# A change to a kernel

A Trainium2 kernel in raw Bass. Each change is traced through the code before it is run; then its result is given, and at the end why.

## The inputs

From the reference program:

~~~python
D_MODEL = 2048
BATCH = 1
SEQ = 1024
DEPTH = 1
D_MIX = D_MODEL
D_HGRN = D_MIX // 2
D_GLA = D_MIX - D_HGRN
HGRN_DK = 128
HGRN_HEADS = D_HGRN // HGRN_DK
HGRN_DV = D_HGRN // HGRN_HEADS
GLA_HEADS = 4
GLA_DK_TOTAL = D_GLA // 2
GLA_DK = GLA_DK_TOTAL // GLA_HEADS
GLA_DV = D_GLA // GLA_HEADS
GLA_GATE_RANK = 16
GLA_GATE_TAU = 16.0
PLE_DIM = 256
CHUNK = 64
EPS = 1e-6
IN_SPLITS = [D_HGRN, D_HGRN, D_HGRN, D_HGRN,
             GLA_DK_TOTAL, GLA_DK_TOTAL, D_GLA, D_GLA,
             GLA_GATE_RANK]
D_IN = sum(IN_SPLITS)
kernel_name = "hgrn2_gla_parallel_heads_ple"
_drawn_inputs = setup_inputs
def setup_inputs(seed: int = 0) -> dict:
    key = jax.random.key(seed)
    ks = jax.random.split(key, 16)
    f32 = jnp.float32
    nrm = lambda k, shape, s: (jax.random.normal(k, shape, f32) * s)
    gain = lambda k, shape: 1.0 + 0.02 * jax.random.normal(k, shape, f32)
    return {
        "x": jax.random.normal(ks[0], (BATCH, SEQ, D_MODEL), f32),
        "p": jax.random.normal(ks[1], (DEPTH, BATCH, SEQ, PLE_DIM), f32),
        "norm_mix_w": gain(ks[2], (DEPTH, D_MODEL)),
        "w_in": nrm(ks[3], (DEPTH, D_MODEL, D_IN), D_MODEL ** -0.5),
        "hgrn_lb": nrm(ks[4], (DEPTH + 1, D_HGRN), 0.1),
        "gla_gate_w2": nrm(ks[5], (DEPTH, GLA_GATE_RANK, GLA_DK_TOTAL), GLA_GATE_RANK ** -0.5),
        "gla_gate_b": nrm(ks[6], (DEPTH, GLA_DK_TOTAL), 0.01),
        "hgrn_norm_w": gain(ks[7], (DEPTH, D_HGRN)),
        "gla_norm_w": gain(ks[8], (DEPTH, D_GLA)),
        "w_out": nrm(ks[9], (DEPTH, D_MIX, D_MODEL), D_MIX ** -0.5),
        "ple_proj": nrm(ks[10], (DEPTH, PLE_DIM, D_MODEL), PLE_DIM ** -0.5),
        "ple_norm_w": gain(ks[11], (DEPTH, D_MODEL)),
        "ple_gate_norm_w": gain(ks[12], (DEPTH, D_MODEL)),
        "ple_gate_w": nrm(ks[13], (DEPTH, D_MODEL, D_MODEL), D_MODEL ** -0.5),
        "ple_gate_b": nrm(ks[14], (DEPTH, D_MODEL), 0.01),
        "final_norm_w": gain(ks[15], (D_MODEL,)),
    }
def setup_inputs(seed=0):
    import zlib
    import numpy as np
    out = dict(_drawn_inputs(seed))
    spreads = {}
    factors = {'norm_mix_w': 3.28,
     'hgrn_lb': 8.0,
     'gla_gate_b': 30.002,
     'hgrn_norm_w': 86.989,
     'gla_norm_w': 91.462,
     'ple_norm_w': 200.0,
     'ple_gate_norm_w': 64.0,
     'ple_gate_b': 200.0,
     'final_norm_w': 20.712}
    for name, (base, spread) in spreads.items():
        noise = np.random.default_rng([zlib.crc32(name.encode()), seed]).standard_normal(out[name].shape)
        drawn = base * np.exp(spread * noise) if base else spread * noise
        out[name] = __import__('jax').numpy.asarray(drawn.astype(out[name].dtype))
    for name, factor in factors.items():
        out[name] = (out[name] * factor).astype(out[name].dtype)
    return out
~~~

## The kernel

This version passes the check below. Parts that the changes do not touch are left out, as marked.

~~~python
from contextlib import ExitStack
import numpy as np
import concourse.bass as bass
from concourse import mybir
F32 = mybir.dt.float32
F32R = mybir.dt.float32r
U8 = mybir.dt.uint8
ALU = mybir.AluOpType
ACT = mybir.ActivationFunctionType
AX = mybir.AxisListType
P = 128
SEQ, D = 1024, 2048
KT = D // P
HALVES = 2
TH = SEQ // HALVES
# ... lines 16 to 18 left out
NH, NG = 8, 4
# ... lines 20 to 27 left out
TOKEN_TILES = 6
# ... lines 29 to 63 left out
def tile_free(pair):
    return pair + 2
def slab_columns():
# ... lines 67 to 69 left out
    gv = gk + NG * P
    gz = gv + D_H
# ... lines 72 to 74 left out
    for m in range(NG):
        cols += [gv + 2 * m * P, gv + (2 * m + 1) * P, gk + m * P, gq + m * P,
# ... lines 77 to 80 left out
class Steps:
    def __init__(self, eng, sem, spacer):
        self.eng, self.sem, self.n, self.spacer = eng, sem, 0, spacer
    def mark(self, ins):
        ins.then_inc(self.sem, 1)
        self.n += 1
    def wait(self):
        if self.n:
            self.eng.wait_ge(self.sem, self.n)
    def space(self):
        self.wait()
# ... lines 92 to 98 left out
def build(nc, x_feat, p, slabs, w_glr, w2, vec, lb_rows, masks, restart, ident_d, out, e_scratch, y_scratch, w_sums, t_sums):
    with ExitStack() as ctx:
        def sb(name, shape, dt=F32):
            return ctx.enter_context(nc.sbuf_tensor(name, shape, dt))
        def sem(name):
            return ctx.enter_context(nc.semaphore(name))
# ... lines 105 to 138 left out
        t1, t2 = unit(17), unit(18)
# ... lines 140 to 171 left out
        g_t, g_m = unit(20), unit(21)
# ... lines 173 to 186 left out
        gv_now = sb("gv_now", [P, 2, 4])
# ... lines 188 to 197 left out
        N_TOK = TOKEN_TILES
        f_var, f_tok, f_tmp = small[:, 40:44], small[:, 44:48], small[:, 48:52]
        PART = TH // 2
        z_g, z_m, z_1, z_2 = glr_t, x_lv2[:, :], state_g[:, TH:2 * TH], r_e0[:, :]
# ... lines 202 to 204 left out
        def tokens(part):
            return slice(part * PART, (part + 1) * PART)
        def tok_block(c):
            pair = (tr_ps, acc[0])[c // 2][:, c % 2 * 2 * P:(c % 2 + 1) * 2 * P]
            return (lv_ps + so_ps)[c][:, :], pair
        ROWS_X, ROWS_E, ROWS_H, ROWS_F = (1, 2), (3, 4), (5, 6), (7, 8)
        rows_ps = {1: lv_ps[0], 2: lv_ps[1], 3: so_ps[0], 4: so_ps[1], 5: lv_ps[0], 6: lv_ps[1], 7: tr_ps, 8: ms_ps}
        const_loaded, glrw_loaded = sem("const_loaded"), sem("glrw_loaded")
        const_ready = sem("const_ready")
        lb_arg, lb_exp = sem("lb_arg"), sem("lb_exp")
        first_loaded = sem("first_loaded")
        x_loaded = [sem(f"x_loaded{i}") for i in range(4)]
        x_even = sem("x_even")
        x_squared, x_added, xn_ready = sem("x_squared"), sem("x_added"), sem("xn_ready")
        raw_loaded = [sem("raw_loaded0"), sem("raw_loaded1")]
        w_hi_ready, w_lo_ready = sem("w_hi_ready"), sem("w_lo_ready")
        act_hi_ready, act_lo_ready = sem("act_hi_ready"), sem("act_lo_ready")
        glr_ready, glrt_ready, glrw_hi = sem("glr_ready"), sem("glrt_ready"), sem("glrw_hi")
        glrt_copied, glr_spread, glrt_hi = sem("glrt_copied"), sem("glr_spread"), sem("glrt_hi")
        spread_ready, w2_loaded = sem("spread_ready"), sem("w2_loaded")
        glrw_ready = sem("glrw_ready")
        act_free = sem("act_free")
        xt_used, u3_ready = sem("xt_used"), sem("u3_ready")
# ... lines 228 to 234 stand in the diff
        f_ready, g_ready = sem("f_ready"), sem("g_ready")
        logit_ready = sem("logit_ready")
        hv_ready = sem("hv_ready")
        vtr_ready, v_ready = sem("vtr_ready"), sem("v_ready")
        kt_arg, kt_exp, kt_ready = sem("kt_arg"), sem("kt_exp"), sem("kt_ready")
        qb_exp, qb_ready, elast_ready = sem("qb_exp"), sem("qb_ready"), sem("elast_ready")
        qk_ready, dgps_ready, dg_ready = sem("qk_ready"), sem("dgps_ready"), sem("dg_ready")
        kttr_ready, ktpos_ready = sem("kttr_ready"), sem("ktpos_ready")
        su_ready, s_ready = sem("su_ready"), sem("s_ready")
        lv_arg, lv_exp, lv_in = sem("lv_arg"), sem("lv_exp"), sem("lv_in")
        lv_ready, masked = sem("lv_ready"), sem("masked")
        o_ready, o_copied, oss_ready = sem("o_ready"), sem("o_copied"), sem("oss_ready")
        ovar_ready, oy0_ready, on_ready = sem("ovar_ready"), sem("oy0_ready"), sem("on_ready")
        ontr_ready, y_ready = sem("ontr_ready"), sem("y_ready")
        y_stored = sem("y_stored")
        y_loaded = [sem(f"y_loaded{i}") for i in range(4)]
        p_loaded = [sem("p_loaded0"), sem("p_loaded1")]
        p_hi, p_lo = sem("p_hi"), sem("p_lo")
        e_stored = [sem(f"e_stored{i}") for i in range(len(e_buf))]
        e_again = [sem(f"e_again{i}") for i in range(len(e_back))]
        e_squared, e_added = sem("e_squared"), sem("e_added")
        e_loaded = [sem("e_loaded0"), sem("e_loaded1")]
        e_used = sem("e_used")
        rows_ready, rvar_ready, ry0_ready = sem("rows_ready"), sem("rvar_ready"), sem("ry0_ready")
        xb_loaded = [sem("xb_loaded0"), sem("xb_loaded1")]
        h_sq, h_added = sem("h_sq"), sem("h_added")
        g2_sq, g2_sum, g2_ready = sem("g2_sq"), sem("g2_sum"), sem("g2_ready")
        f_scaled, out_stored = sem("f_scaled"), sem("out_stored")
# ... lines 263 to 269 stand in the diff
            return h * 3 * HEADS + i
        def sig_no(h, i):
            return h * (3 * NH + 2 * NG) + i
        def gate_sp(h, c):
            return c + (HALVES * 3 * HEADS + h * KT)
        def gate_sig(h, c):
            return c + (HALVES * (3 * NH + 2 * NG) + h * KT)
        FILLS_AT = {n: [] for n in range(OUT_SLABS)}
        for k in range(HK):
            FILLS_AT[(5, 5, 5, 5, 6, 6, 7, 7)[k]].append((10, k))
            for a in (11, 12, 13, 14):
                FILLS_AT[4 * (a - 9) + k // 2].append((a, k))
            FILLS_AT[24 + k // 2].append((4, k))
        E_AT = {n: range(4 * (n - 8), 4 * (n - 8) + 4) for n in range(8, 16)}
        OUT_PAIR = t_of(S_OUT) // 2
        WIDE = 8
        out_banks = [acc[0], acc[1], tr_ps, ms_ps]
        out_free = [acc_free[0], acc_free[1], sem("tr_free"), sem("ms_free")]
        def out_place(n, j):
# ... lines 289 to 293 left out
        def out_done(n):
            return tile_free(out_turn(n))
        def gate_pair(h, i):
            return i + (OUT_PAIR + WIDE + (OUT_SLABS - WIDE) // 2 + h * KT // 2)
# ... lines 298 to 316 left out
        def _(sp):
# ... lines 318 to 359 left out
            for t in range(E_TILES):
                sp.wait_ge(acc_free[t % 2], tile_free(t // 2))
# ... lines 362 to 458 left out
            for part in range(2):
                for u, (n0, n1) in enumerate(((0, 4), (4, N_TOK))):
                    sp.wait_ge(tok_scaled, part * NC_ + 2 * u + 2)
                    sp.dma_start(out[1, n0:n1, :, tokens(part)].rearrange("k p n -> p k n"), work[:, n0:n1, tokens(part)]
                                 ).then_inc(out_stored, 16)
                for n in range(N_TOK, KT, 2):
                    sp.wait_ge(f_scaled, KT + part * (KT - N_TOK) + (n + 2 - N_TOK))
                    sp.dma_start(out[1, n:n + 2, :, tokens(part)].rearrange("k p n -> p k n"), work[:, n:n + 2, tokens(part)]
                                 ).then_inc(out_stored, 16)
            sp.wait_ge(out_stored, (KT + 2 * (2 + (KT - N_TOK) // 2)) * 16)
        @block.gpsimd
        def _(pool):
            for s, credit in ((w_lo_ready, 2), (acc_ready, 2), (acc_free[0], 1), (acc_free[1], 1), (out_free[2], 1), (out_free[3], 1),
# ... lines 472 to 482 left out
            def add_to(dst, src):
                return g.dma_start(dst, src, accum_op=ALU.add, max_dma_last_dim=4096)
# ... lines 485 to 553 left out
        def _(pe):
# ... lines 555 to 558 left out
            def slab(g, par, pair, hooks=None, fill=None, frees=False, turned=False):
                hooks = hooks or {}
                pe.wait_ge(acc_free[par], pair + 1)
# ... lines 562 to 603 left out
            def v_transpose(R, nb, h, pair):
                pe.wait_ge(glrt_ready, h + 1)
                pe.wait_ge(acc_free[nb - 1], tile_free(pair))
# ... lines 607 to 722 left out
            for t in range(E_TILES):
                es, e, h = t // KT, t % KT // 2, t % 2
                pe.wait_ge(acc_free[h], t // 2 + 1)
# ... lines 726 to 753 left out
            def g_pair(h, i, hooks=({}, {}), fill=None, frees=False):
                for par in range(2):
                    g = s_gate(h) + par
                    slab(i * 2 + g, par, gate_pair(h, i), hooks[par],
# ... lines 758 to 773 left out
            slab(g - 1, 0, gate_pair(1, 7))
            pe.wait_ge(acc_free[1], gate_pair(1, 7) + 1)
            for part in range(2):
                for k in range(KT):
# ... lines 778 to 781 left out
                    last = passes(z_ps[part], w_hi[1][:, k // 8, cols], w_lo[1][:, k // 8, cols],
                                  act_hi[:, k, tokens(part)], act_lo[:, k, tokens(part)], k == 0, k == KT - 1)
                last.then_inc(acc_ready, 1)
            def row_products(part):
                pe.wait_ge(g2_ready, 2 * KT - 1)
                pe.wait_ge(z_sq, part + 1)
                for u in range(2):
                    toks = slice((2 * part + u) * C, (2 * part + u + 1) * C)
                    nc.tensor.matmul(z_rows[part][:, u:u + 1], g_sum[1][:, toks], ones[:, 0:1], start=True, stop=True)
                    last = nc.tensor.matmul(z_rows[part][:, 2 + u:3 + u], z_1[:, toks], ones[:, 0:1], start=True, stop=True)
                last.then_inc(rows_ready, 1)
            def by_token(part):
                pe.wait_ge(g2_ready, KT + N_TOK)
                if part:
                    pe.wait_ge(acc_free[0], tile_free(gate_pair(1, 7)))
                for c in range(2 * part, 2 * part + 2):
                    for n in range(N_TOK):
                        to = tok_block(c)[n // 4][:, n % 4 * P:(n % 4 + 1) * P]
                        last = nc.tensor.transpose(to, tile(1, n)[:, c * C:(c + 1) * C], ident[:, :])
                last.then_inc(tok_ready, 1)
            def factors(part):
                pe.wait_ge(diag_ready, part + 1)
                pe.wait_ge(z_arg, part + 1)
                for u in range(2):
                    c = 2 * part + u
                    last = nc.tensor.matmul(z_ps[part][:, u * C:(u + 1) * C], ones[:, :], f_diag[:, c * C:(c + 1) * C], start=True, stop=True)
                last.then_inc(fbc_ready, 1)
            row_products(0)
            by_token(0)
            factors(0)
            row_products(1)
            by_token(1)
            factors(1)
        @block.scalar
        def _(act):
            st = Steps(act, act_steps, lambda: nc.scalar.copy(act_dummy[:, :], vecs[:, 0:1]))
            A = nc.scalar.activation
            act.preload_act_table_set("natural_log_exp_and_others")
            def split_weights(g, par, js=(0, 1), gate=False):
                if not isinstance(g, int):
                    act.wait_ge(acc_ready, tile_done(t_of(g - 2)) + (OUT_SLABS if gate else 0))
                elif g >= 4:
                    act.wait_ge(acc_ready, slab_done(g - 2))
                elif g >= 2:
                    act.wait_ge(acc_ready, tile_done((g - 2) * KT + KT - 1))
                for j in js:
                    act.wait_ge(raw_loaded[j], g * 16 + 16)
                    nc.scalar.copy(w_hi[par][:, j, :], w_raw[j][:, :]).then_inc(w_hi_ready, 1)
            def softplus(no, src, ready_sem, ready_val, bias=None):
                act.wait_ge(ready_sem, ready_val)
                act.wait_ge(ls_ready, no + 1)
                st.mark(A(t1, src, ACT.Abs) if bias is None else A(t1, src, ACT.Abs, bias=bias))
                st.wait()
                st.mark(A(t1, t1, ACT.Exp, scale=-1.0))
                st.wait()
                A(t1, t1, ACT.Ln, bias=1.0).then_inc(sp_ready, 1)
            def sigmoid(no):
                act.wait_ge(ls_ready, no + 2)
                A(t2, t2, ACT.Exp).then_inc(sig_ready, 1)
            def row_rsqrt(no, dst, tmp):
                act.wait_ge(rvar_ready, no)
                st.mark(A(tmp, rows_ps[no][:, :], ACT.Ln))
                st.wait()
                A(dst, tmp, ACT.Exp, scale=-0.5).then_inc(ry0_ready, 1)
            def fill_high(a, k):
# ... lines 847 to 876 left out
                place, src, scale = act_place(a, k), fill_src(a, k), fill_scale(a, k)
                if scale is None:
                    nc.scalar.copy(act_hi[:, place, :], src).then_inc(act_hi_ready, 1)
                else:
                    A(act_hi[:, place, :], src, ACT.Copy, scale=scale).then_inc(act_hi_ready, 1)
            def x1_square(k):
                act.wait_ge(x_added, k + KT)
                A(x1_sq, feat[:, bass.ds(k, 1), :].rearrange("p o n -> p (o n)"), ACT.Square).then_inc(x_squared, 1)
            def rec_decays(R):
                act.wait_ge(kt_arg, R + 1)
                A(kt, kt, ACT.Exp).then_inc(kt_exp, 1)
                A(qb, b_t, ACT.Exp).then_inc(qb_exp, 1)
                A(e_last.rearrange("p (b c) -> p b c", b=2), chunk_last(b_t, 0), ACT.Exp).then_inc(elast_ready, 1)
            def rec_level(R, l):
                act.wait_ge(lv_arg, R * LEVELS + (l + 1))
                A(x_lv[l % 3], x_lv[l % 3], ACT.Exp).then_inc(lv_exp, 1)
# ... lines 893 to 897 left out
            def v_copy_feat(t, par, vb):
                act.wait_ge(acc_ready, tile_done(t))
                A(v_feat[:, vb * TH:(vb + 1) * TH], acc[par][:, :], ACT.Copy).then_inc(acc_free[par], 1)
# ... lines 901 to 906 left out
            def o_rsqrt(R):
                act.wait_ge(ovar_ready, R + 1)
                st.mark(A(o_tmp, o_var, ACT.Ln))
                st.wait()
                A(o_r, o_tmp, ACT.Exp, scale=-0.5).then_inc(oy0_ready, 1)
            def o_squares(R, nb):
                act.wait_ge(o_copied, R + 2)
                for c in range(NC_):
                    ins = A(junk[:, c * nb * P:(c + 1) * nb * P], on_pos[:, c * nb * P:(c + 1) * nb * P],
# ... lines 916 to 918 left out
            def f_gate(h, n):
                softplus(n * 3 + sp_no(h, 0), acc[1][:, :], acc_ready, tile_done(n * SLABS_H + t_of(s_in(h) + 1)))
                sigmoid(n * 3 + sp_no(h, 0))
                act.wait_ge(f_ready, h * NH + (n + 1))
                A(t2, t2, ACT.Ln).then_inc(g_ready, 1)
# ... lines 924 to 929 left out
            def hgrn_iteration(h, n, first=False):
# ... lines 931 to 945 left out
                softplus(sg - 1, acc[1][:, :], acc_ready, tile_done(t_of(s - 1)))
                if first:
                    k_copy(R)
                    sigmoid(sg - 1)
                else:
                    sigmoid(sg - 1)
# ... lines 952 to 970 left out
                softplus(sg + 1, acc[0][:, :], acc_ready, tile_done(t_of(s + 2)))
                sigmoid(sg + 1)
# ... lines 973 to 975 left out
            def gla_iteration(h, m, rec_nb, fill=None):
# ... lines 977 to 983 left out
                softplus(sg - 1, acc[1][:, :], acc_ready, tile_done(t_of(s - 1)))
                sigmoid(sg - 1)
# ... lines 986 to 999 left out
                softplus(sg, ms_ps[:, :], logit_ready, h * NG + (m + 1), bias=hv_now[:, 0:1])
# ... lines 1001 to 1005 left out
                softplus(sg + 1, acc[0][:, :], acc_ready, tile_done(t_of(s + 4)))
                sigmoid(sg + 1)
# ... lines 1008 to 1026 left out
            for t in range(E_TILES):
# ... lines 1028 to 1031 left out
                nc.scalar.copy(e_buf[u], acc[t % 2][:, :]).then_inc(acc_free[t % 2], 1)
                if 3 <= t <= 10:
# ... lines 1034 to 1037 left out
                    A(x_sq[k % 8], feat[:, k, :], ACT.Square).then_inc(x_squared, 1)
# ... lines 1039 to 1055 left out
            A(lb_t[:, :, :], lb_t[:, :, :], ACT.Exp).then_inc(lb_exp, 1)
# ... lines 1057 to 1066 left out
            softplus(sp_no(0, 1), acc[0][:, :], acc_ready, tile_done(t_of(base + 2)))
            sigmoid(sp_no(0, 1))
# ... lines 1069 to 1086 left out
            def out_square(n, j):
# ... lines 1088 to 1092 left out
                A(t1, tile(h, c), ACT.Square).then_inc(h_sq, 1)
# ... lines 1094 to 1105 left out
            def e_square(j):
                buf = e_back[j % len(e_back)]
                act.wait_ge(e_again[j % len(e_back)], j // len(e_back) * 16 + 16)
                A(buf, buf, ACT.Square).then_inc(e_squared, 1)
# ... lines 1110 to 1118 left out
            softplus(sp_no(2, -1), acc[1][:, :], acc_ready, tile_done(t_of(S_OUT - 1)))
            sigmoid(sp_no(2, -1))
# ... lines 1121 to 1150 left out
                for j in E_AT.get(n, ()):
                    e_square(j)
                if n == 21:
                    row_rsqrt(ROWS_E[0], r_e[0], e_sum[0])
                if n == 25:
                    row_rsqrt(ROWS_E[1], r_e[1], e_sum[1])
                if n == 27:
                    row_rsqrt(ROWS_H[0], r_h[0], h_sum[0])
                for a, k in FILLS_AT[n]:
                    fill_high(a, k)
                out_parts(n)
                if n < OUT_SLABS - 1:
                    st.fresh()
            for k in range(HK, KT):
                if k == KT - 2:
                    split_weights(S_OUT + OUT_SLABS + 1, 1, (0,))
                fill_high(4, k)
            split_weights(S_OUT + OUT_SLABS + 1, 1, (1,))
            out_square(n, 1)
# ... lines 1170 to 1184 stand in the diff
            row_rsqrt(ROWS_H[1], r_h[1], h_sum[1])
            st.fresh()
            with act.Fori(2, KT // 2 - 1) as i:
                g_pair(0, i)
                st.fresh()
# ... lines 1190 to 1221 stand in the diff
            def z_rsqrt(part):
                cols = slice(2 * part, 2 * part + 2)
                act.wait_ge(z_var, part + 1)
                st.mark(A(f_tmp[:, cols], f_var[:, cols], ACT.Ln))
                st.wait()
                A(f_tok[:, cols], f_tmp[:, cols], ACT.Exp, scale=-0.5).then_inc(z_y0, 1)
            def z_token(part, u):
                n0, n1 = ((0, 4), (4, N_TOK))[u]
                act.wait_ge(tok_ready, part + 1)
                act.wait_ge(tok_factor, part + 1)
# ... lines 1232 to 1247 stand in the diff
        def _(vec_e):
            v = nc.vector
            st = Steps(vec_e, vec_steps, lambda: v.memset(vec_dummy[:, :], 0.0))
            def newton(r, y0, var, tmp):
                st.mark(v.tensor_tensor(tmp, y0, y0, ALU.mult))
                st.wait()
                st.mark(v.tensor_tensor(tmp, tmp, var, ALU.mult))
                st.wait()
                st.mark(v.tensor_scalar(tmp, tmp, -0.5, 1.5, ALU.mult, ALU.add))
                st.wait()
                return v.tensor_tensor(r, y0, tmp, ALU.mult)
            def low_weights(g, par, js=(0, 1)):
                for j in js:
                    vec_e.wait_ge(w_hi_ready, g * 2 + (j + 1))
                    v.tensor_tensor(w_lo[par][:, j, :], w_raw[j][:, :], w_hi[par][:, j, :].bitcast(F32),
                                    ALU.subtract).then_inc(w_lo_ready, 1)
            def row_factors(no, dst, total):
                vec_e.wait_ge(rows_ready, no)
                v.tensor_scalar(rows_ps[no][:, :], rows_ps[no][:, :], 1.0 / D, EPS, ALU.mult, ALU.add).then_inc(rvar_ready, 1)
                vec_e.wait_ge(ry0_ready, no)
                st.mark(newton(dst, dst, rows_ps[no][:, :], total))
                st.wait()
            def fill_low(a, k):
                vec_e.wait_ge(act_hi_ready, fill_no(a, k))
                place, src, scale = act_place(a, k), fill_src(a, k), fill_scale(a, k)
                if scale is None:
                    v.tensor_tensor(act_lo[:, place, :], src, act_hi[:, place, :].bitcast(F32), ALU.subtract
                                    ).then_inc(act_lo_ready, 1)
                else:
                    v.scalar_tensor_tensor(out=act_lo[:, place, :], in0=src, scalar=scale,
                                           in1=act_hi[:, place, :].bitcast(F32), op0=ALU.mult, op1=ALU.subtract
                                           ).then_inc(act_lo_ready, 1)
            def x_add(no, src):
                vec_e.wait_ge(x_squared, no + (1 - KT // 2))
                v.tensor_tensor(sq_sum[:, :], sq_sum[:, :], src, ALU.add).then_inc(x_added, 1)
# ... lines 1283 to 1286 left out
            def log_sigmoid(no, src):
                vec_e.wait_ge(sp_ready, no + 1)
                st.wait()
                v.scalar_tensor_tensor(out=t2, in0=src, scalar=0.0, in1=t1, op0=ALU.min, op1=ALU.subtract
                                       ).then_inc(ls_ready, 1)
            def silu(sig, dst, src, scale, par):
                vec_e.wait_ge(sig_ready, sig + 1)
                v.scalar_tensor_tensor(out=dst, in0=src, scalar=scale, in1=t2, op0=ALU.mult, op1=ALU.mult
                                       ).then_inc(acc_free[par], 1)
            def rec_begin(R):
                st.wait()
                v.tensor_tensor(kt.rearrange("p (b c n) -> p b c n", b=2, n=C), chunk_last(b_t, C),
                                b_t.rearrange("p (b c n) -> p b c n", b=2, n=C), ALU.subtract).then_inc(kt_arg, 1)
                v.tensor_tensor(qk, q_t, k_t, ALU.mult).then_inc(qk_ready, 1)
            def level_arg(R, l):
                s = 1 << l
                x, mid = x_lv[l % 3], last_lower(b_t, s)
                st.mark(v.tensor_tensor(level_keys(x, s), mid, lower_tokens(b_t, s), ALU.subtract))
                v.tensor_tensor(level_queries(x, s), upper_tokens(b_t, s), mid, ALU.subtract).then_inc(lv_arg, 1)
# ... lines 1306 to 1311 left out
            def mask_level(R, l):
# ... lines 1313 to 1315 left out
                st.wait()
# ... lines 1317 to 1324 left out
            def state_chain(R, nb, state, h):
# ... lines 1326 to 1330 left out
                for c in range(NC_ - h):
                    st.wait()
                    dst = s_in_t[:, (c + 1) * w:(c + 2) * w] if c < NC_ - 1 else state
                    ps = so_ps[(c * nb) // NC_][:, (c * nb) % NC_ * P:((c * nb) % NC_ + nb) * P]
                    if h or c:
                        ins = v.scalar_tensor_tensor(out=dst, in0=s_in_t[:, c * w:(c + 1) * w], scalar=e_last[:, c:c + 1],
                                                     in1=ps, op0=ALU.mult, op1=ALU.add)
# ... lines 1338 to 1340 left out
            def o_copy(R, nb):
# ... lines 1342 to 1345 left out
                for c in range(NC_):
                    ps = so_ps[(c * nb) // NC_][:, (c * nb) % NC_ * P:((c * nb) % NC_ + nb) * P]
                    ins = v.scalar_tensor_tensor(out=on_pos[:, c * w:(c + 1) * w], in0=v_pos[:, c * w:(c + 1) * w],
                                                 scalar=diag[:, c:c + 1], in1=ps, op0=ALU.mult, op1=ALU.add)
                    st.mark(ins) if c < NC_ - 1 else ins.then_inc(o_copied, 1)
            def o_norm(R, nb):
                w = nb * P
                vec_e.wait_ge(oss_ready, R + 1)
                v.tensor_scalar(o_var, o_ss, 1.0 / (nb * P), EPS, ALU.mult, ALU.add).then_inc(ovar_ready, 1)
                vec_e.wait_ge(oy0_ready, R + 1)
                st.mark(newton(o_r, o_r, o_var, o_tmp))
                st.wait()
# ... lines 1358 to 1369 left out
            def head_constants(r0, r, w2_m=None):
                st.wait()
                st.mark(v.tensor_copy(hv_rec[:, 0:3], hv_now[:, 0:3]))
                st.wait()
                if w2_m is not None:
# ... lines 1375 to 1377 left out
                    st.wait()
                    low = slice(P // 2, P)
                    st.mark(v.tensor_tensor(w2_now[low, :], w2_raw[low, :], w2_now[low, :].bitcast(F32), ALU.subtract))
                v.tensor_copy(hv_now[:, 0:3], head_vec[:, bass.ds(r * 3, 3)]).then_inc(hv_ready, 1)
            def glr_low(h):
                vec_e.wait_ge(glrt_hi, h + 1)
                for rows in (slice(32, 64), slice(96, 128)):
                    ins = v.tensor_tensor(glr_r[rows, :], ms_ps[rows, :], glr_r[rows, :].bitcast(F32), ALU.subtract)
                    st.mark(ins) if rows.start == 32 else ins.then_inc(glrt_ready, 1)
            def f_gate(h, n):
                no = n * 3 + sp_no(h, 0)
                pair = n * 2 + t_of(s_in(h)) // 2
                log_sigmoid(no, acc[1][:, :])
                vec_e.wait_ge(sig_ready, n * 3 + (sig_no(h, 0) + 1))
                v.tensor_scalar(t2, t2, hv_now[:, 1:2], hv_now[:, 0:1], ALU.mult, ALU.add).then_inc(acc_free[1], 1)
                vec_e.wait_ge(acc_free[1], tile_free(pair))
                st.mark(v.tensor_scalar(k_t, t2, -1.0, 1.0, ALU.mult, ALU.add))
                st.wait()
                v.tensor_scalar(t2, t2, LN_MIN, None, ALU.max).then_inc(f_ready, 1)
            def running_sums():
                st.mark(v.tensor_tensor_scan(b_t[:, 0:2 * C], restart_sb[:, 0:2 * C], t2[:, 0:2 * C],
                                             0.0, ALU.mult, ALU.add))
                back = slice(4 * C - 1, 2 * C - 1, -1)
                st.mark(v.tensor_tensor_scan(b_t[:, back], restart_sb[:, back], t2[:, back],
                                             0.0, ALU.mult, ALU.add))
# ... lines 1403 to 1405 left out
            def q_gate(h, n):
                log_sigmoid(n * 3 + sp_no(h, 1), acc[0][:, :])
                silu(n * 3 + sig_no(h, 1), q_t, acc[0][:, :], SCALE, 0)
                vec_e.wait_ge(acc_free[0], tile_free(n * 2 + (t_of(s_in(h)) // 2 + 1)))
            def rec_first(R, z_no, z_sig, z_dst, next_slab, fill=None):
# ... lines 1411 to 1418 left out
                log_sigmoid(z_no, acc[1][:, :])
                silu(z_sig, z_dst, acc[1][:, :], 1.0, 1)
# ... lines 1421 to 1459 left out
            def gla_iteration(h, m, rec_nb, fill=None):
# ... lines 1461 to 1477 left out
                v.tensor_copy(k_t, acc[0][:, :]).then_inc(acc_free[0], 1)
# ... lines 1479 to 1483 left out
                st.mark(v.tensor_scalar(t2, ms_ps[:, :], hv_now[:, 0:1], 0.0, ALU.add, ALU.min))
                st.wait()
                v.tensor_tensor(t2, t2, t1, ALU.subtract).then_inc(ls_ready, 1)
                vec_e.wait_ge(ls_ready, sg + 2)
                running_sums()
                st.wait()
# ... lines 1490 to 1493 left out
                v.tensor_scalar(q_t, acc[1][:, :], SCALE, None, ALU.mult).then_inc(acc_free[1], 1)
# ... lines 1495 to 1501 left out
                log_sigmoid(sg + 1, acc[0][:, :])
                vec_e.wait_ge(y_ready, R + 2)
                silu(sig, zs[:, 0:TH], acc[0][:, :], 1.0, 0)
                vec_e.wait_ge(acc_free[0], tile_free(pair + 2))
                vec_e.wait_ge(acc_free[1], tile_free(pair + 1))
# ... lines 1507 to 1519 left out
            def constants():
# ... lines 1521 to 1524 left out
                v.tensor_tensor(glr_w[:, :, RANK:2 * RANK], glr_raw.rearrange("p (k n) -> p k n", n=RANK),
                                glr_w[:, :, 0:RANK].bitcast(F32), ALU.subtract).then_inc(glrw_ready, 1)
                st.mark(v.tensor_tensor(lb_t[:, 0, :], lb_sb[:, 0, :], lb_sb[:, 1, :], ALU.max))
                st.wait()
                st.mark(v.tensor_tensor(lb_t[:, 1, :], lb_sb[:, 1, :], lb_t[:, 0, :], ALU.subtract))
                st.wait()
                v.tensor_tensor(lb_t[:, 0, :], lb_sb[:, 0, :], lb_t[:, 0, :], ALU.subtract).then_inc(lb_arg, 1)
                vec_e.wait_ge(lb_exp, 1)
                st.mark(v.tensor_tensor(lb_sb[:, 0, :], lb_t[:, 0, :], lb_t[:, 1, :], ALU.add))
                st.wait()
                st.mark(v.reciprocal(lb_sb[:, 1, :], lb_sb[:, 0, :]))
                st.wait()
                hvec = head_vec.rearrange("p (r n) -> p r n", n=3)
                st.mark(v.tensor_tensor(hvec[:, 0:NH, 0], lb_t[:, 0, :], lb_sb[:, 1, :], ALU.mult))
                st.wait()
                st.mark(v.tensor_scalar(hvec[:, 0:NH, 1], hvec[:, 0:NH, 0], -1.0, 1.0, ALU.mult, ALU.add))
# ... lines 1541 to 1549 left out
            for h in range(HALVES):
                if h == 0:
                    low_weights(0, 0, (0,))
                else:
                    vec_e.wait_ge(cols_hi, 1)
                    v.tensor_tensor(w_lo[0][:, 1, first], w_raw[1][:, first], w_hi[0][:, 1, first].bitcast(F32),
                                    ALU.subtract).then_inc(cols_lo, 1)
                for k in range(2):
                    vec_e.wait_ge(p_hi, 2 * h + (k + 1))
                    a = E_SPLIT + 2 * h + k
                    v.tensor_tensor(act_lo[:, a, :], p_raw[h][:, k * TH:(k + 1) * TH],
                                    act_hi[:, a, :].bitcast(F32), ALU.subtract).then_inc(p_lo, 1)
            vec_e.wait_ge(cols_lo, 1)
            vec_e.wait_ge(w_hi_ready, 2)
            v.tensor_tensor(w_lo[0][:, 1, rest], w_raw[1][:, rest], w_hi[0][:, 1, rest].bitcast(F32),
                            ALU.subtract).then_inc(w_lo_ready, 1)
            st.wait()
            for k in range(KT):
                vec_e.wait_ge((x_even, x_squared)[k % 2], k // 2 + 1)
                v.tensor_tensor(sq_sum[:, :], sq_sum[:, :], x_sq[k % 8], ALU.add).then_inc(x_added, 1)
# ... lines 1570 to 1598 left out
            for h in range(HALVES):
                if h:
                    st.wait()
# ... lines 1602 to 1615 left out
            def x_part(q):
# ... lines 1617 to 1622 left out
                st.wait()
                if q < 8 or q >= 24:
                    ins = v.tensor_tensor(tile(h, c), feat[:, HK + c, :] if q < 8 else tile(h, c), xt_sb[q % 2], ALU.add)
                else:
                    ins = v.tensor_tensor(tile(h, c), xt_sb[q % 2], tile(h, c), ALU.subtract)
                ins.then_inc(xt_used, 1)
            def out_part(n, j):
# ... lines 1630 to 1636 left out
                if what == P6:
                    vec_e.wait_ge(out_free[out_place(n - 4, j)], out_done(n - 4))
                    v.tensor_tensor(feat[:, HK + c, :], feat[:, HK + c, :], ps, ALU.subtract).then_inc(free, 1)
                    vec_e.wait_ge(free, out_done(n))
                    st.mark(v.tensor_tensor(work[:, c, :], feat[:, HK + c, :], work[:, HK + c, :], ALU.add))
# ... lines 1642 to 1645 left out
                if what == P7:
                    v.tensor_tensor(feat[:, HK + c, :], feat[:, HK + c, :], ps, ALU.add).then_inc(u3_ready, 1)
                    vec_e.wait_ge(u3_ready, c + 1)
                    v.tensor_tensor(dst, dst, feat[:, HK + c, :], ALU.subtract).then_inc(free, 1)
                else:
                    v.tensor_tensor(dst, dst, ps, ALU.add if what == P3 else ALU.subtract).then_inc(free, 1)
            def out_end(n, j):
                if (n, j) in ENDS_AT:
# ... lines 1654 to 1656 left out
                    v.tensor_tensor(h_sum[h], h_sum[h], t1, ALU.add).then_inc(h_added, 1)
                    vec_e.wait_ge(h_added, q + 1)
            def e_add(j):
                total = e_sum[j // KT]
                vec_e.wait_ge(e_squared, j + 1)
                v.tensor_tensor(total, total, e_back[j % len(e_back)], ALU.add).then_inc(e_added, 1)
# ... lines 1663 to 1665 left out
            log_sigmoid(sp_no(2, -1), acc[1][:, :])
# ... lines 1667 to 1711 left out
                    fill_low(a, k)
                out_part(n, 0)
                out_end(n - 1, 1)
                if n < OUT_SLABS - 1:
                    out_part(n, 1)
                    out_end(n, 0)
                    st.fresh()
            for k in range(HK, KT):
                if k == KT - 2:
                    low_weights(S_OUT + OUT_SLABS + 1, 1, (0,))
                fill_low(4, k)
            low_weights(S_OUT + OUT_SLABS + 1, 1, (1,))
            out_part(n, 1)
            out_end(n, 0)
            out_end(n, 1)
            st.mark(v.memset(g_sum[0], 0.0))
            st.fresh()
            def g_first(h, i, par):
                c = i * 2 + par
# ... lines 1731 to 1740 stand in the diff
                if more_slabs:
                    low_weights(c + (s_gate(h) + 2), par)
                vec_e.wait_ge(e_loaded[par], i * 16 + (h * KT * 8 + 16))
# ... lines 1744 to 1750 stand in the diff
                v.tensor_tensor(g_t, tile(h, c), g_m, ALU.add).then_inc(g2_sum, 1)
                vec_e.wait_ge(g2_sum, c + (h * KT + 1))
                st.mark(v.tensor_scalar(tile(h, c), g_t, gv[:, 2:3], None, ALU.mult))
                if in_front_of_sum is not None:
                    in_front_of_sum()
                vec_e.wait_ge(g2_sq, c + (h * KT + 1))
                v.tensor_tensor(g_sum[h], g_sum[h], t1, ALU.add).then_inc(g2_ready, 1)
                vec_e.wait_ge(g2_ready, c + (h * KT + 1))
            def g_tile(h, i, par, more_slabs=True):
                g_first(h, i, par)
                g_rest(h, i, par, more_slabs)
            def f_scale(h, n):
                v.tensor_tensor(tile(h, n), tile(h, n), f_r[h], ALU.mult).then_inc(f_scaled, 1)
            for par in range(2):
                g_tile(0, 0, par)
            st.fresh()
            for par in range(2):
                g_tile(0, 1, par)
            row_factors(ROWS_H[1], r_h[1], h_sum[1])
# ... lines 1770 to 1782 left out
            low_weights(s_gate(0) + 17, 1, (0,))
            g_first(0, 7, 1)
            low_weights(s_gate(0) + 17, 1, (1,))
            g_rest(0, 7, 1, False)
            for par in range(2):
                g_tile(1, 0, par)
            row_factors(ROWS_F[0], f_r[0], g_sum[0])
            st.fresh()
            with vec_e.Fori(1, 5) as i:
                for par in range(2):
                    g_tile(1, i, par)
                    for u in range(2):
                        f_scale(0, i * 4 + (2 * par + u - 4))
                st.fresh()
            with vec_e.Fori(5, 7) as i:
                for par in range(2):
                    g_tile(1, i, par)
                st.fresh()
            gv, c = gv_now[:, 1, :], KT - 1
# ... lines 1802 to 1812 stand in the diff
                st.mark(v.tensor_tensor(z_m[:, cols], z_m[:, cols], z_2[:, cols], ALU.mult))
                st.wait()
                v.tensor_tensor(z_g[:, cols], tile(1, c)[:, cols], z_m[:, cols], ALU.add).then_inc(z_sum, 1)
                vec_e.wait_ge(z_sum, part + 1)
                st.mark(v.tensor_scalar(tile(1, c)[:, cols], z_g[:, cols], gv[:, 2:3], None, ALU.mult))
            def z_variance(part):
                lo = 2 * part
                vec_e.wait_ge(rows_ready, ROWS_F[1] + part)
                st.mark(v.tensor_scalar(f_tmp[:, lo:lo + 2], z_rows[part][:, 0:2], 1.0 / D, EPS, ALU.mult, ALU.add))
                st.wait()
                v.scalar_tensor_tensor(out=f_var[:, lo:lo + 2], in0=z_rows[part][:, 2:4], scalar=1.0 / D,
                                       in1=f_tmp[:, lo:lo + 2], op0=ALU.mult, op1=ALU.add).then_inc(z_var, 1)
            def z_factor(part):
                lo = slice(2 * part, 2 * part + 2)
                vec_e.wait_ge(z_y0, part + 1)
                newton(f_tok[:, lo], f_tok[:, lo], f_var[:, lo], f_tmp[:, lo]).then_inc(tok_factor, 1)
                vec_e.wait_ge(tok_factor, part + 1)
                st.mark(v.tensor_scalar(f_diag[:, 2 * part * C:(2 * part + 1) * C], ident[:, :], f_tok[:, 2 * part:2 * part + 1],
                                        None, ALU.mult))
                v.tensor_scalar(f_diag[:, (2 * part + 1) * C:(2 * part + 2) * C], ident[:, :], f_tok[:, 2 * part + 1:2 * part + 2],
                                None, ALU.mult).then_inc(diag_ready, 1)
            def z_scale(part, n0, n1):
                vec_e.wait_ge(fbc_ready, part + 1)
                st.wait()
                for n in range(n0, n1):
                    v.tensor_tensor(tile(1, n)[:, tokens(part)], tile(1, n)[:, tokens(part)], z_ps[part], ALU.mult).then_inc(f_scaled, 1)
# ... lines 1839 to 1860 stand in the diff
    out = np.zeros((C, LEVELS, 2, 2, C // 2), np.float32)
    for l in range(LEVELS):
        s = 1 << l
        u = np.arange(C // 2)[None, :]
        same = j // (2 * s) == u // s
        out[:, l, 0, :, :] = (same & (j % (2 * s) < s))[:, None, :]
        out[:, l, 1, :, :] = (same & (j % (2 * s) >= s))[:, None, :]
    return out.reshape(C, LEVELS * 2 * C)
def kernel(**inputs):
    import concourse.bacc as bacc
    from concourse.bass_utils import run_bass_kernel_spmd
    a = {k: np.asarray(v) for k, v in inputs.items()}
    w_in = a["w_in"][0]
    def slab_of(w, c0):
        return w[:, c0:c0 + P].reshape(2, KT // 2, P, P).transpose(0, 2, 1, 3).reshape(2, P, 1024)
    ple = a["ple_proj"][0].reshape(2, P, 2, 1024)
    slabs = np.stack([ple[:, :, e, :] for e in range(2)]
                     + [slab_of(w_in, c) for c in slab_columns()]
# ... lines 1879 to 1918 left out
~~~

## The check

Each version is built for the chip and then run in the instruction-level simulator with its race detector on. The run must end, and the outputs must be finite and agree with the reference within bounds. A version can fail by a data race, a semaphore race, a deadlock, NaN or inf, wrong values, a read of memory that it has not written, or a refusal by the build. The simulator fills memory that was never written with NaN and refuses most reads of bytes that still belong to an earlier tile.

## Change 1, to the kernel above

~~~diff
--- before.py
+++ after.py
@@ -228,7 +228,6 @@
         copied, summed = sem("copied"), sem("summed")
         t_copied, t_summed = sem("t_copied"), sem("t_summed")
         t_in_loaded = [sem(f"t_in_loaded{i}") for i in range(len(t_in))]
-        g_arg = sem("g_arg")
         acc_ready = sem("acc_ready")
         acc_free = [sem("acc_free0"), sem("acc_free1")]
         sp_ready, ls_ready, sig_ready = sem("sp_ready"), sem("ls_ready"), sem("sig_ready")
@@ -263,7 +262,7 @@
         tok_ready, tok_factor, tok_scaled = sem("tok_ready"), sem("tok_factor"), sem("tok_scaled")
         diag_ready, fbc_ready = sem("diag_ready"), sem("fbc_ready")
         cols_hi, cols_lo = sem("cols_hi"), sem("cols_lo")
-        z_arg, z_sp, z_ls, z_sig = sem("z_arg"), sem("z_sp"), sem("z_ls"), sem("z_sig")
+        z_arg, z_sig = sem("z_arg"), sem("z_sig")
         z_sum, z_sq, z_var, z_y0 = sem("z_sum"), sem("z_sq"), sem("z_var"), sem("z_y0")
         act_steps, vec_steps = sem("act_steps"), sem("vec_steps")
         def sp_no(h, i):
@@ -1170,15 +1169,15 @@
             st.fresh()
             def g_split(h, c, par):
                 split_weights(c + (s_gate(h) + 2), par, gate=True)
-            def g_gate(h, c):
-                softplus(gate_sp(h, c), g_t, g_arg, c + (h * KT + 1))
-                sigmoid(gate_sp(h, c))
+            def g_gate(h, c, par, i):
+                act.wait_ge(acc_free[par], tile_free(gate_pair(h, i)))
+                A(t2, g_t, ACT.Sigmoid, bias=gv_now[:, par, 0:1]).then_inc(sig_ready, 1)
                 act.wait_ge(g2_sum, c + (h * KT + 1))
                 A(t1, g_t, ACT.Square).then_inc(g2_sq, 1)
             def g_pair(h, i):
                 for par in range(2):
                     g_split(h, i * 2 + par, par)
-                    g_gate(h, i * 2 + par)
+                    g_gate(h, i * 2 + par, par, i)
             g_pair(0, 0)
             st.fresh()
             g_pair(0, 1)
@@ -1190,32 +1189,23 @@
             g_split(0, 14, 0)
             for k in range(HK):
                 fill_high(5, k)
-            g_gate(0, 14)
+            g_gate(0, 14, 0, 7)
             for k in range(HK, KT):
                 fill_high(5, k)
                 if k in (11, 14):
                     split_weights(s_gate(0) + 17, 1, (int(k == 14),))
-            g_gate(0, 15)
+            g_gate(0, 15, 1, 7)
             g_pair(1, 0)
             row_rsqrt(ROWS_F[0], f_r[0], g_sum[0])
             st.fresh()
             with act.Fori(1, KT // 2 - 1) as i:
                 g_pair(1, i)
                 st.fresh()
-            g_gate(1, 14)
+            g_gate(1, 14, 0, 7)
             bias = gv_now[:, 1, 0:1]
-            def z_soft(part):
-                x = z_1[:, tokens(part)]
+            def z_sigmoid(part):
                 act.wait_ge(z_arg, part + 1)
-                st.mark(A(x, z_g[:, tokens(part)], ACT.Abs, bias=bias))
-                st.wait()
-                st.mark(A(x, x, ACT.Exp, scale=-1.0))
-                st.wait()
-                A(x, x, ACT.Ln, bias=1.0).then_inc(z_sp, 1)
-            def z_sigmoid(part):
-                x = z_2[:, tokens(part)]
-                act.wait_ge(z_ls, part + 1)
-                A(x, x, ACT.Exp, bias=bias).then_inc(z_sig, 1)
+                A(z_2[:, tokens(part)], z_g[:, tokens(part)], ACT.Sigmoid, bias=bias).then_inc(z_sig, 1)
             def z_square(part):
                 act.wait_ge(z_sum, part + 1)
                 A(z_1[:, tokens(part)], z_g[:, tokens(part)], ACT.Square).then_inc(z_sq, 1)
@@ -1232,16 +1222,15 @@
                 for c in range(2 * part, 2 * part + 2):
                     A(work[:, n0:n1, c * C:(c + 1) * C], tok_block(c)[u].rearrange("p (k n) -> p k n", n=C), ACT.Copy,
                       scale=f_tok[:, c:c + 1]).then_inc(tok_scaled, 1)
-            z_soft(0)
             z_sigmoid(0)
+            z_sigmoid(1)
+            act.preload_act_table_set("natural_log_exp_and_others")
             z_square(0)
-            z_soft(1)
+            z_square(1)
             z_rsqrt(0)
-            z_sigmoid(1)
+            z_rsqrt(1)
             z_token(0, 0)
-            z_square(1)
             z_token(0, 1)
-            z_rsqrt(1)
             z_token(1, 0)
             z_token(1, 1)
         @block.vector
@@ -1731,10 +1720,8 @@
                 gv = gv_now[:, par, :]
                 st.mark(v.tensor_copy(gv[:, 0:3], g_vec[:, bass.ds(c * 3, 3)]))
                 vec_e.wait_ge(acc_ready, tile_done(c + t_of(s_gate(h))) + OUT_SLABS)
+                st.wait()
                 v.tensor_tensor(g_t, acc[par][:, :], r_h[h], ALU.mult).then_inc(acc_free[par], 1)
-                vec_e.wait_ge(acc_free[par], tile_free(gate_pair(h, i)))
-                st.wait()
-                v.tensor_scalar(g_t, g_t, gv[:, 0:1], None, ALU.add).then_inc(g_arg, 1)
             def g_rest(h, i, par, more_slabs=True, in_front_of_sum=None):
                 c = i * 2 + par
                 gv = gv_now[:, par, :]
@@ -1744,7 +1731,6 @@
                 v.scalar_tensor_tensor(out=g_m, in0=e_in[par], scalar=gv[:, 1:2], in1=r_e[h],
                                        op0=ALU.mult, op1=ALU.mult).then_inc(e_used, 1)
                 vec_e.wait_ge(e_used, c + (h * KT + 1))
-                log_sigmoid(gate_sp(h, c), g_t)
                 vec_e.wait_ge(sig_ready, gate_sig(h, c) + 1)
                 st.mark(v.tensor_tensor(g_m, g_m, t2, ALU.mult))
                 st.wait()
@@ -1802,11 +1788,6 @@
             def z_product(part):
                 vec_e.wait_ge(acc_ready, slab_done(SLABS - 1) + part)
                 v.tensor_tensor(z_g[:, tokens(part)], z_ps[part], r_h[1][:, tokens(part)], ALU.mult).then_inc(z_arg, 1)
-            def z_logs(part):
-                vec_e.wait_ge(z_sp, part + 1)
-                vec_e.wait_ge(z_arg, part + 1)
-                v.scalar_tensor_tensor(out=z_2[:, tokens(part)], in0=z_g[:, tokens(part)], scalar=gv[:, 3:4], in1=z_1[:, tokens(part)],
-                                       op0=ALU.min, op1=ALU.subtract).then_inc(z_ls, 1)
             def z_gate(part):
                 cols = tokens(part)
                 vec_e.wait_ge(z_sig, part + 1)
@@ -1839,22 +1820,17 @@
             g_first(1, 7, 0)
             st.mark(v.tensor_copy(gv[:, 0:3], g_vec[:, c * 3:c * 3 + 3]))
             st.wait()
-            st.mark(v.tensor_scalar(gv[:, 3:4], gv[:, 0:1], -1.0, None, ALU.mult))
             vec_e.wait_ge(e_loaded[1], KT * 16)
             st.mark(v.scalar_tensor_tensor(out=z_m, in0=e_in[1], scalar=gv[:, 1:2], in1=r_e[1], op0=ALU.mult, op1=ALU.mult))
             g_rest(1, 7, 0, False, in_front_of_sum=lambda: z_product(0))
-            z_logs(0)
+            z_product(1)
             z_gate(0)
-            z_product(1)
+            z_gate(1)
             z_variance(0)
-            z_logs(1)
+            z_variance(1)
             z_factor(0)
-            z_gate(1)
-            z_scale(0, N_TOK, N_TOK + 4)
-            z_variance(1)
-            z_scale(0, N_TOK + 4, N_TOK + 6)
             z_factor(1)
-            z_scale(0, N_TOK + 6, KT)
+            z_scale(0, N_TOK, KT)
             z_scale(1, N_TOK, KT)
 def level_masks():
     j = np.arange(C)[:, None]
~~~

### Trace

**Step 1. The hunks, in order.**
- Semaphore `g_arg` is removed.
- Semaphores `z_sp` and `z_ls` are removed; `z_arg` and `z_sig` stay.
- ACT `g_gate`: softplus plus Exp becomes one `ACT.Sigmoid` from `g_t` to `t2` with bias `gv_now[:, par, 0:1]`, after a wait on `acc_free[par]`. It increments `sig_ready`.
- The calls `g_gate(0, 14, 0, 7)`, `g_gate(0, 15, 1, 7)` and `g_gate(1, 14, 0, 7)` get the new arguments. `z_soft` goes, and `z_sigmoid` reads `z_g` and writes `z_2`.
- ACT tail: the order becomes sigmoid 0, 1, a table preload, square 0, 1, rsqrt 0, 1, then four `z_token` calls.
- Vector `g_first`: `st.wait()` moves ahead of the `g_t` multiply, and the bias add is removed.
- Vector `g_rest`: `log_sigmoid` is removed. `z_logs` is removed.
- Vector tail: product 1, gate 0, 1, variance 0, 1, factor 0, 1, scale 0, 1. The `gv[:, 3:4]` write is removed.
- PE code is in no hunk.

**Step 2. Does ACT's Sigmoid see complete inputs?** For h=0, i=0, par=0, Vector issues the `gv` copy as a mark, then `st.wait()`, then `v.tensor_tensor(g_t, acc[par][:, :], r_h[h], ALU.mult).then_inc(acc_free[par], 1)`. ACT waits for `tile_free(gate_pair(h, i))`, which is pair + 2. The old Vector code waited for that same value right after this same increment. Both `g_t` and `gv[:, 0:1]` have landed when the wait passes. A middle trip, h=1, i=3, par=1, uses the same affine expression, and (1, 7, 0) is the last. Inputs are covered.

**Step 3. Can ACT overwrite `t2` while Vector still reads it?** The reader for tile c is `st.mark(v.tensor_tensor(g_m, g_m, t2, ALU.mult))` followed by `st.wait()`. The `acc_free` increment for tile c+1 is issued after that, so ACT's write for c+1 follows the completed read. `t1` is written by Square after `g2_sum`. Vector's read of it ends before the `g2_ready` wait at the end of `g_rest`. Closed by those two waits.

**Step 4. Is `g_t` safe, and is the bias right?** `g_t` is overwritten by `tile + g_m` only after the `sig_ready` wait, so Sigmoid has read it. The old `g_t` held the bias; the new one does not, and ACTIVATE computes `func(scale * in + bias)`. The later `g_t` is the sum, so nothing else needed the biased value. The next tile's `gv` copy for the same `par` follows `sig_ready` of the earlier tile. The arithmetic agrees.

**Step 5. Counts on `sig_ready`, `sp_ready` and `ls_ready`.** One `sig_ready` increment per gate tile remains, and tile (1, 15) uses `z_sig` as before. The gates no longer increment `sp_ready` or `ls_ready`. The last printed user of those is `sp_no(2, -1)`, ahead of the gates. No printed wait is starved.

**Step 6. Activation tables.** Sigmoid belongs to another set than Ln with Exp. The Trainium skill's ScalarE page says a compiler pass puts a load before each activation that needs one, and that cheap functions appear in every set. `row_rsqrt(ROWS_F[0], ...)` between gates then costs switches. The Trainium skill does not say how `preload_act_table_set` interacts with that pass, so nothing is concluded from it.

**Step 7. New writer of `z_2`.** `z_2` is `r_e0`. Its last reader as `r_e[0]` is the `g_m` product of tile (0, 15), followed by an `e_used` wait. ACT writes it after `z_arg`, which is much later. The bias in `gv_now[:, 1, 0:1]` is copied and waited on before `z_product(0)`. `z_gate` reads `z_2` after `z_sig`. Ordered.

**Step 8. Tail, Vector against PE: can `z_variance(1)` be satisfied where it now stands?** Its wait is `vec_e.wait_ge(rows_ready, ROWS_F[1] + part)`, that is 8 + 1 = 9. The numbered row totals are 1 to 7 for X, E, H and F[0]. `row_products(0)` makes 8, and `row_products(1)` makes 9.

PE's order is unchanged: `row_products(0)`, `by_token(0)`, `factors(0)`, `row_products(1)`. `factors(0)` begins with `pe.wait_ge(diag_ready, part + 1)`, so it needs `diag_ready` ≥ 1. That increment has one printed source, the last instruction of `z_factor(0)`. Vector now issues `z_variance(0)`, `z_variance(1)`, `z_factor(0)` in that order.

Run by hand:
- Vector finishes both products and both gates. ACT supplies `z_sig` 2, then `z_sq` 1 and 2.
- PE runs `row_products(0)`, so `rows_ready` = 8, then `by_token(0)`.
- Vector's `z_variance(0)` passes at 8, so `z_var` = 1.
- Vector's `z_variance(1)` waits for 9.
- PE's `factors(0)` waits for `diag_ready` 1, at value 0.
- ACT finishes `z_rsqrt(0)` (`z_y0` = 1), then waits in `z_rsqrt(1)` for `z_var` 2.

Vector waits for PE, and PE waits for Vector. Neither stream can pass its wait.

**Step 9. Could something else release the cycle?** A starting credit on `rows_ready` or `diag_ready` could stand only in unprinted lines. A credit on `rows_ready` would have let the old variance read run before its products existed, and one on `diag_ready` would have let the old `factors` read `f_diag` early. In the old order `z_factor(0)` preceded `z_variance(1)`, so PE reached `row_products(1)`. The interleaving that was removed carried that dependency.

**Step 10. Remaining tail on ACT.** `z_token(0, 0)` needs `tok_factor` 1, also from `z_factor(0)`, and ACT now reaches it only after `z_rsqrt(1)`. That adds a third blocked engine but not a separate cause. The SP waits on `tok_scaled` and `f_scaled` for half 1 are starved in turn.

**Step 11. Weighing.** The gate rewrite in the loops holds. The reordered tail has a cycle that does not depend on timing: Vector at `rows_ready` ≥ 9, PE at `diag_ready` ≥ 1. No race or wrong value was found that would be met before it. The forecast is a deadlock at the end of the kernel.

Verdict before the run: it deadlocks (chance of passing: 2 in 100).

### Result

The version deadlocked.

~~~text
DeadlockException: Deadlock detected!
simulate(): machine quiescent with 19 timeline(s) still parked — deadlock:
  core 0 I-10945: parked on SemWait { wait: SyncWait { sync_type: semaphore, id: 233, ant_name: Some("z_var"), wait_mode: sem_ge_imm, wait_value: Some(2), wait_reg: None }, receive_overhead_ns: 8 }
  core 0 I-1287: parked on SemWait { wait: SyncWait { sync_type: semaphore, id: 224, ant_name: Some("tok_scaled"), wait_mode: sem_ge_imm, wait_value: Some(2), wait_reg: None }, receive_overhead_ns: 0 }
  core 0 I-14851: parked on SemWait { wait: SyncWait { sync_type: semaphore, id: 210, ant_name: Some("rows_ready"), wait_mode: sem_ge_imm, wait_value: Some(9), wait_reg: None }, receive_overhead_ns: 7 }
[cut]
~~~

## Trying a fix

Step 8 found this cycle: the message's `rows_ready` wait for 9 is `z_variance(1)`, `z_var` for 2 is `z_rsqrt(1)`, and `tok_scaled` for 2 is the starved store. PE's `diag_ready` wait is not in the cut message. Only `z_factor(0)` ahead of `z_variance(1)` breaks it.

~~~diff
--- before.py
+++ after.py
@@ -1828,6 +1828,6 @@
             z_gate(1)
             z_variance(0)
+            z_factor(0)
             z_variance(1)
-            z_factor(0)
             z_factor(1)
             z_scale(0, N_TOK, KT)
~~~

`z_rsqrt(0)` needs only `z_var` 1, so `z_factor(0)` can raise `diag_ready` to 1. PE then passes `factors(0)` and runs `row_products(1)`, since both squares are already issued. `rows_ready` reaches 9, and `z_rsqrt(1)` and `z_factor(1)` follow. No count changes, and the two halves use separate columns of `f_var`, `f_tmp` and `f_tok`. The remaining risk is a fault in the Sigmoid rewrite that the deadlock hid, or a clash in unprinted placements; both seem small. Chance of passing: 90 in 100.

The patched version passed the check.

The patched version passes, which confirms that the new Vector order frees the tail; it was not run on a chip. It cures the fault and gives up one part of the regrouping: neither the two variances nor the two factors stand together any longer. "Only `z_factor(0)` ahead of `z_variance(1)` breaks it" is too strong: by the code, `row_products(1)` ahead of `factors(0)` on PE would too (not run).

## Why change 1 failed

An engine's stream does not pass its own unmet wait. That is how the code's per-engine order is read, and the parked waits agree. The change put a part 1 wait of Vector ahead of the part 0 increment that PE needed first; the old order had them the other way round. The Trainium skill's page on debugging hangs names unsatisfiable semaphore waits as a cause, so a chip would hang too.

The trace in hindsight. The forecast of a deadlock was right, and step 8 decided it. Step 9 argued in part about credits that could stand in unprinted lines; the result settles it for `rows_ready`, whose wait stayed parked. Of step 10's starved waits, the first on `tok_scaled` shows in the message as well. Step 6 named the table switches but drew nothing from the preload. The patched version passes with the one preload that the change added beside the one at the start of ACT's stream, so the check shows no fault there; what the loads cost was not measured. The steps on the gate rewrite agree with that pass.

To carry over. When one engine's stream is reordered, check the issue order of the engines it exchanges semaphores with: a wait must not be placed ahead of an increment that another engine needs before it can meet that wait. Here the wait was for part 1 and the increment was for part 0.
